# A change to a kernel

A Trainium2 kernel in raw Bass. Each change is traced through the code before it is run; then its result is given, and at the end why.

## The inputs

From the reference program:

~~~python
D_MODEL = 1024
BATCH = 1
SEQ = 256
DEPTH = 1
MEM_LEN = 256
D_CONV = D_MODEL
CONV_KERNEL = 31
D_SHORT = D_MODEL
SHORT_KERNEL = 3
D_POOL = D_MODEL
POOL_WINDOWS = (2, 4, 8, 16)
N_POOL_GROUPS = 4
POOL_GROUP = D_POOL // N_POOL_GROUPS
N_BRANCHES = 3
D_IN_PROJ = 2 * D_CONV + 3 * D_SHORT + D_POOL + N_BRANCHES * D_MODEL
N_XHEADS = 4
XHEAD_DIM = D_MODEL // N_XHEADS
N_EXPERTS = 32
TOP_K = 4
D_EXPERT = D_MODEL
SWIGLU_LIMIT = 7.0
SWIGLU_ALPHA = 1.702
EXPERT_BLOCK = 128
DEEPNORM_ALPHA = float((2 * DEPTH) ** 0.25)
DEEPNORM_BETA = float((8 * DEPTH) ** -0.25)
LN_EPS = 1e-5
DEPTH_2 = 2
HEAD_DIM = 64
N_SB_HEADS = 8
N_MOBA_HEADS = 8
N_ATT_HEADS = N_SB_HEADS + N_MOBA_HEADS
ATT_W = N_ATT_HEADS * HEAD_DIM
SB_QBLOCK = 128
MOBA_BLOCK = 256
MOBA_TOPK = 3
MOBA_QBLOCK = 32
N_RET_HEADS = 4
RET_DK = D_MODEL // N_RET_HEADS
RET_DV = 2 * RET_DK
RET_QK_W = N_RET_HEADS * RET_DK
RET_V_W = N_RET_HEADS * RET_DV
RET_CHUNK = 128
D_FF = -(-8 * D_MODEL // 768) * 256
def setup_inputs(seed=0):
    out = dict(first_inputs(seed))
    for name, value in second_inputs(seed + 1).items():
        if name != "x":
            out[name + "_2"] = value
    return out
def setup_inputs(seed=0):
    import zlib
    import numpy as np
    out = dict(_drawn_inputs(seed))
    spreads = {}
    factors = {'mem_ln_g': 4.962,
     'mem_ln_b': 2.891,
     'ln_a_b': 4.214,
     'b_a_out': 3.791,
     'b_gu': 8.0,
     'b_down': 8.0,
     'ret_gn_2': 2.883}
    for name, (base, spread) in spreads.items():
        noise = np.random.default_rng([zlib.crc32(name.encode()), seed]).standard_normal(out[name].shape)
        drawn = base * np.exp(spread * noise) if base else spread * noise
        out[name] = __import__('jax').numpy.asarray(drawn.astype(out[name].dtype))
    for name, factor in factors.items():
        out[name] = (out[name] * factor).astype(out[name].dtype)
    return out
~~~

## The kernel

This version passes the check below. Parts that the changes do not touch are left out, as marked.

~~~python
from contextlib import ExitStack
import concourse.bass as bass
import numpy as np
from concourse import mybir
F32 = mybir.dt.float32
F32R = mybir.dt.float32r
I32 = mybir.dt.int32
U32 = mybir.dt.uint32
ALU = mybir.AluOpType
ACT = mybir.ActivationFunctionType
AX_X = mybir.AxisListType.X
P = 128
D = 1024
T = 256
DC = D // P
TT = T // P
COLS = 512
RING = 4
HIGHS = 3
ERING = 6
HALF = COLS // 2
# ... lines 22 to 26 left out
NEXP, TOPK = 32, 4
CAP = 64
# ... lines 29 to 37 left out
ADA_SETS = (range(0, 12), range(12, 14), range(14, 16), range(16, 24))
ADA_SUMS = len(ADA_SETS[3])
# ... lines 40 to 44 left out
PARAMS = [("b_in", 72), ("conv_a_w", TAPS_A * DC), ("conv_b_w", TAPS_B * DC), ("mem_ln_g", DC), ("mem_ln_b", DC),
          ("conv_a_b", DC), ("ln_a_g", DC), ("ln_a_b", DC), ("b_a_out", DC), ("pool_scale", DC), ("ln1_g", DC),
          ("ln1_b", DC), ("ln2_g", DC), ("ln2_b", DC), ("c_2", DC),
          ("norm_gains_2", 4 * DC), ("ret_gn_2", 16), ("ada_b_2", 96), ("b_gu", NEXP * 16)]
# ... lines 49 to 53 left out
CONST1 = [("ident", P), ("later", P), ("before", P), ("slot", P), ("band", len(WINDOWS) * BAND), ("router_b", NEXP)]
# ... lines 55 to 73 left out
class Plan:
    def __init__(self):
        self.tiles = []
# ... lines 77 to 81 left out
        self.loaded = [0] * RING
        self.stops = []
        self.shift = 0
    def tile(self, parts):
        t = Tile(parts)
        t.n = len(self.tiles)
        t.slot = (t.n + self.shift) % RING
        self.loaded[t.slot] += 16 * len(parts) - (0 if t.n else 16)
        t.loaded = self.loaded[t.slot]
        self.tiles.append(t)
# ... lines 92 to 94 left out
    def block(self, parts, rows=D, token=False, before_last=None, by_half=False):
# ... lines 96 to 100 left out
        for k0 in range(0, rows, D):
            k1 = min(k0 + D, rows)
# ... lines 103 to 120 left out
        for j, g in enumerate(b.groups):
            last = b.units[-1] if token else b.units[-2 + j]
            self.done[g], self.unit_of[g] = last.done - (1 - j if token else 0), last.n
# ... lines 124 to 136 left out
def build_program(nc, a, consts1, consts2, decay, params, rows, out):
    with ExitStack() as ctx:
# ... lines 139 to 141 left out
        def sem(name):
            if name not in sems:
                sems[name] = ctx.enter_context(nc.semaphore(name))
            return sems[name]
        bank = [ctx.enter_context(nc.psum_tensor(f"bank{i}", [P, 512], F32)) for i in range(4)]
        pair = [ctx.enter_context(nc.psum_tensor(f"pair{i}", [P, 1024], F32)) for i in range(2)]
        bank += [pair[i // 2][:, 512 * (i % 2):512 * (i % 2 + 1)] for i in range(4)]
        heads2 = [p[:, :].rearrange("p (b n) -> p b n", b=2)[:, :, 0:384] for p in reversed(pair)]
        ring = [sb(f"ring{i}", [P, DC, COLS]) for i in range(ERING)]
        slot_bytes = DC * COLS * 4
        ring_at = nc.sbuf_base - ERING * slot_bytes
        def alias(name, shape, offset):
            return nc.alloc_sbuf_tensor_at(name, shape, F32R, offset=offset)
        ring_low = [alias(f"ring_low{i}", [P, DC, COLS], ring_at + i * slot_bytes) for i in range(RING)]
        w_high = [alias(f"w_high{i}", [P, DC, HALF], ring_at + RING * slot_bytes + i * slot_bytes // 2) for i in range(2)]
        w_high.append(sb("w_high2", [P, DC, HALF], F32R))
# ... lines 158 to 163 stand in the diff
        arena_r = alias("arena_r", [P, 9 * DC * T], arena_at)
        a_pad = sb("a_pad", [P, DC, T + TAPS_A - 1])
        cv_pad = sb("cv_pad", [P, DC, T + TAPS_B - 1])
        par = sb("par", [P, NPARAM])
        c1 = sb("c1", [P, NC1])
        ones = sb("ones", [P, P])
        ones_at = sb("ones_at", [P, 32 + ADA_SUMS - 1])
        eps = sb("eps", [P, 3])
        rstd = sb("rstd", [P, T])
        small = sb("small", [P, 64])
        silu_c = sb("silu_c", [P, 32 * DC + ADA_WIDTH - 1])
        rows4 = sb("rows4", [P, ADA_WIDTH])
# ... lines 176 to 187 left out
        ident = k1("ident")
# ... lines 189 to 204 left out
        O_SIG, O_GB, O_GC, O_V, O_POOL, O_G = D, 2 * D, 3 * D, 4 * D, 5 * D, 6 * D
# ... lines 206 to 212 left out
        def ada_tiles(n):
            for _ in range(n):
# ... lines 215 to 221 left out
                elif i < ADA_SETS[3].start:
# ... lines 223 to 239 left out
        for i in range(2):
            plan_gate("c", 2 * D, i)
            branch_out["c", i] = Block()
            branch_out["c", i].groups = plan_products(2)
        for i in range(2):
            plan_gate("b", D, i)
# ... lines 246 to 280 left out
        N1, PRODUCTS1, UNITS1 = len(plan.tiles), plan.products, len(plan.units)
# ... lines 282 to 291 left out
        ak.append(plan.block([(qkv_w, D, 512)]))
        av.append(plan.block([(qkv_w, 2 * D, 512)], token=True))
        aq.append(plan.block([(qkv_w, 512, 512)]))
        ak.append(plan.block([(qkv_w, D + 512, 512)]))
# ... lines 296 to 298 left out
        av.append(plan.block([(qkv_w, 2 * D + 512, 512)], token=True))
# ... lines 300 to 324 left out
        turn_h.append(plan.turn())
        rq = [plan.block([(ret_w, 512 * i, 512)]) for i in range(2)]
        rk = [plan.block([(ret_w, D + 512 * i, 512)]) for i in range(2)]
        rv = [plan.block([(ret_w, 2 * D + 512 * i, 512)], token=True) for i in range(4)]
        rg, ret_turn = [], []
        for i in range(RH):
            rg.append(plan.block([(ret_w, 4 * D + 512 * i, 512)]))
            ret_turn.append(plan_products(2))
        ro = [plan.block([(a["ret_w_o_2"][0], 512 * i, 512)], rows=2 * D, token=True, by_half=i == 1) for i in range(2)]
        plan_feed_forward(1)
        plan.stop()
        loaded = [sem(f"loaded{i}") for i in range(RING)]
        evac = [sem(f"evacuated{i}") for i in range(BANKS)]
        last_of = {plan.tiles[n].slot: n for n in range(N1)}
        first_slots = sorted(last_of, key=last_of.get)
        SPARE, UNDER, FRONT = ERING, ERING + 1, ERING + 2
        flat = [ring[k][:, :, :].rearrange("p c n -> p (c n)") for k in range(ERING)]
        flat += [spare[:, :, :].rearrange("p j n -> p (j n)"), arena[:, 6 * DC * T:8 * DC * T], arena[:, 0:2 * DC * T]]
        gu_held = [f.rearrange("p (k n) -> p k n", k=2) for f in flat]
        down_held = [f.rearrange("p (k n) -> p k n", k=4) for f in flat]
        held_loaded = [sem(f"expert_loaded{i}") for i in range(len(flat))]
        steady = first_slots + [RING, RING + 1]
        def taken(e, part):
            return (6 * e + part - 2 if part < RING else 6 * e + part + 4) if not isinstance(e, int) or e else (
                part if part < RING else part + 4)
        first_held = [UNDER, SPARE, RING + 1] + first_slots + [RING, FRONT]
        steady_from = NEXP // 2
        first_tiles = sorted((taken(e, part), e, part) for e in range(steady_from + 1) for part in range(6))
        first_tiles = first_tiles[0:taken(steady_from + 1, 0)]
        places, loads, held_by, extra, step = {}, [0] * len(flat), {}, 0, 0
        for n, e, part in first_tiles:
            while first_held[step % len(first_held)] >= ERING and extra == EXTRA_USES:
                step += 1
            b = first_held[step % len(first_held)]
            step, extra = step + 1, extra + (b >= ERING)
            loads[b] += 1
            places[e, part] = b, loads[b], held_by.get(b)
# ... lines 362 to 373 stand in the diff
                return b, n + behind[b]
            return steady[part], e
        last_slots = first_slots[0:2]
        def at(t):
            return ring[t.slot]
        def ahead(g):
            u = plan.unit_of[g]
            return min([u + HIGHS - 1] + [stop for stop in plan.stops if stop >= u])
        def raw_part(u):
            if u.token:
                return at(u.tile)[:, u.k_in:u.k_in + u.kc, :]
            return at(u.tile)[:, 0:u.kc, u.j * HALF:(u.j + 1) * HALF]
        def low_part(u):
# ... lines 387 to 389 left out
        def high_part(u):
            high = w_high[u.n % HIGHS]
            if u.token:
                return high[:, :, :].rearrange("p c n -> p (c n)").rearrange("p (k n) -> p k n", n=COLS)[:, 0:u.kc, :]
# ... lines 394 to 402 left out
        def row(t):
# ... lines 404 to 408 left out
        xg_s, xgT = cut(e0, 512), cut(e0 + 512, 512).rearrange("p (h c j) -> p h c j", h=2, c=4)
# ... lines 410 to 420 left out
        bdown = cv_pad[:, :, :].rearrange("p c t -> p (c t)")[:, RH * T:RH * T + D]
# ... lines 422 to 429 left out
        MAXIT = T // CAP * NEXP
# ... lines 431 to 467 left out
        ada_sums = beside[:, 0:2 * D].rearrange("p (s n) -> p s n", s=4)
        lent = beside.rearrange("p (k n) -> p k n", k=DC)
        cv_flat = cv_pad[:, :, :].rearrange("p c t -> p (c t)")
        early_sums = [cv_flat[:, RH * T:RH * T + COLS], cv_flat[:, RH * T + COLS:RH * T + 2 * COLS], ada_acc,
                      c2[:, NC2 + 256:NC2 + 256 + COLS], ada_acc]
# ... lines 473 to 480 left out
        row_end = cut(17408, D)
        gate_row, gate_diag = beside[:, 2 * D:3 * D], beside[:, 3 * D:4 * D]
        gated = [cut(DC * T + 512 * i, 512) for i in range(2)]
        junk, sums = cut(DC * T + 1024, D), small[:, 0:4]
# ... lines 485 to 527 left out
        def cols(name):
            return lambda c: pc(name, c)
        n_conv = Norm(conv, sq, conv, cols("ln_a_g"), cols("ln_a_b"), ones, 0)
        def mcol(layer, j):
            return lambda c: mod[:, 48 * layer + DC * j + c:48 * layer + DC * j + c + 1]
        def scol(k):
            return lambda c: gscale[:, DC * k + c:DC * k + c + 1]
        t_mem = Turn(turn_mem, mem_tok, cols("mem_ln_g"), cols("mem_ln_b"), memT)
        t_1 = Turn(turn_1, tokens(8), cols("ln1_g"), cols("ln1_b"), x1T)
        t_2 = Turn(turn_2, tokens(8), cols("ln2_g"), cols("ln2_b"), x2T)
        inv_diag = [k1("before"), k1("slot")]
        t_h = [Turn(turn_h[k], x_tok, scol(k), mcol(k // 2, 3 * (k % 2)), big(6), inv_diag) for k in range(4)]
        def turned_part(t, i, h):
            g = t.block.groups[2 * i + h]
            return g, [(t.dst[:, 4 * h + k, P * i:P * (i + 1)], bank[g % BANKS][:, P * k:P * (k + 1)], 4 * h + k)
                       for k in range(4)]
        block = ctx.enter_context(nc.Block())
# ... lines 545 to 551 stand in the diff
                rows_k, chunks_k = slice(512 * k, 512 * (k + 1)), slice(4 * k, 4 * (k + 1))
                sp.dma_start(xT[:, chunks_k, :],
                             a["xT"][rows_k, :].rearrange("(c p) t -> p c t", p=P)).then_inc(sem(f"x_in{k}"), 16)
                sp.dma_start(ring[plan.tiles[0].slot][:, chunks_k, first_col:first_col + HALF],
                             first[rows_k, :].rearrange("(k p) n -> p k n", p=P)).then_inc(sem(f"first_cols{k}"), 16)
            def load_tile(t):
                if t.n >= RING and not N1 <= t.n < N1 + RING:
                    for name, value in plan.tiles[t.n - RING].freed:
                        sp.wait_ge(sem(name), value)
                for w, at_col, kc in t.parts[0 if t.n else 1:]:
                    if w is None:
                        sp.dma_start(ring[t.slot][:, :, 0:256],
                                     a["pool_w"][0].rearrange("g (k p) n -> p (g k) n", p=P)).then_inc(loaded[t.slot], 16)
                    else:
# ... lines 566 to 574 stand in the diff
                else:
                    sp.dma_start(down_held[b], down_rows(e if row is None else row, part - RING)).then_inc(
                        held_loaded[b], 16)
            first_home = {places[e, part][0]: (e, part) for _, e, part in reversed(first_tiles)
                          if places[e, part][2] is None}
            def first_tile(b):
                e, part = first_home[b]
                expert_tile(e, part, b)
            load_tile(plan.tiles[0])
            sp.dma_start(par[:, :], params).then_inc(sem("par_in"), 16)
            for t in plan.tiles[1:4]:
                load_tile(t)
            sp.dma_start(mem_tok, a["mem"].rearrange("(i p) f -> p i f", p=P)).then_inc(sem("mem_in"), 16)
# ... lines 588 to 594 left out
            for t in plan.tiles[4:N1]:
                if t.n == xv[1].units[0].tile.n + 1:
                    sp.wait_ge(sem("mixed"), 12)
                    sp.dma_start(rows_1, rows[:, 0:2 * D]).then_inc(sem("rows_in"), 16)
# ... lines 599 to 613 left out
                if t.n == xo[1].units[0].tile.n:
# ... lines 615 to 617 left out
                    first_tile(RING + 1)
                    sp.wait_ge(sem("x_scores"), XHEADS)
                    sp.dma_start(rows_2, rows[:, 2 * D:4 * D]).then_inc(sem("rows_in"), 16)
            sp.wait_ge(sem("x_split"), s_attn[2])
            sp.dma_start(rw, a["router_w"][0].rearrange("(k p) e -> p k e", p=P)).then_inc(sem("router_in"), 16)
            sp.dma_start(bdown[0:NEXP, :], a["b_down"][0]).then_inc(sem("router_in"), 16)
            for slot in first_slots:
                for name, value in plan.tiles[last_of[slot]].freed:
                    sp.wait_ge(sem(name), value)
                first_tile(slot)
            sp.wait_ge(sem("mm_done"), xo[1].units[1].done)
            first_tile(RING)
            sp.wait_ge(sem("tok_ready"), TT * (t_2.n + 1))
            first_tile(FRONT)
# ... lines 632 to 648 stand in the diff
                sp.dma_start(down_held[slot][:, 0:part, :],
                             down_rows(NEXP - 1, k)[:, 0:part, :]).then_inc(held_loaded[slot], 16)
            sp.dma_start(down_held[last_slots[1]][:, 2:4, :], down_rows(NEXP - 1, 1)[:, 2:4, :]).then_inc(sem("last_rows"), 16)
            sp.wait_ge(sem("m_gather"), rest + 2)
            sp.dma_start(rows_3, rows[:, 4 * D:6 * D]).then_inc(sem("rows_in"), 16)
            for t in plan.tiles[N1:]:
                if t.n < N1 + RING:
                    k = first_slots.index(t.slot)
                    sp.wait_ge(sem("tiles_taken"), taken(rest + 1, k) + (7 if t.slot in last_slots else 1))
                if t.n == down[1][0].units[0].tile.n:
                    sp.wait_ge(sem("ret_split"), RH)
                    sp.dma_start(row_end, rows[:, 6 * D:7 * D]).then_inc(sem("rows_in"), 16)
# ... lines 661 to 668 left out
        def _(pe):
# ... lines 670 to 678 left out
            def feature(b, x, units=(0, 1, 2, 3, 4, 5), turned=None):
                for u in [b.units[i] for i in units if i < len(b.units)]:
# ... lines 681 to 684 left out
                    if turned and u is b.units[0]:
# ... lines 686 to 716 left out
            def token(b, x, ready=None, units=(0, 1, 2, 3, 4, 5)):
                steps = [(b.units[k], i) for k in units if k < len(b.units) for i in range(TT)]
                if b.by_half and b.units[-1] is steps[-1][0]:
                    a0, a1, b0, b1 = steps[-4:]
                    steps[-4:] = [a0, b0, a1, b1]
                for u, i in steps:
# ... lines 723 to 727 left out
                    for k in range(u.kc):
# ... lines 729 to 731 left out
                        if i == 0 and ready is not None:
                            name, before, chunks = ready
                            pe.wait_ge(sem(name), before + kk // chunks + 1)
# ... lines 735 to 738 left out
            def turn(t, between=None):
                for i in range(TT):
# ... lines 741 to 743 left out
                    for h in range(2):
                        turned = open_group(t.block.groups[2 * i + h])
                        for k in range(4):
# ... lines 747 to 750 left out
                            else:
                                mm = pe.transpose(dst, x, ident)
# ... lines 753 to 768 left out
            def ada_product(i):
                s = [i in members for members in ADA_SETS].index(True)
                j, last = i - ADA_SETS[s].start, i == ADA_SETS[s].stop - 1
                arrived(ada[i])
                for k in range(DC):
                    o, at_col = 32 * (k % 4), 32 * k + ADA_WIDTH - 1 - j
                    mm = pe.matmul(ada_bank[s][o:o + 32, :], silu_c[:, at_col:at_col + 32], at(ada[i])[:, k, :],
                                   start=j == 0 and k < 4, stop=last and k >= 4, skip_group_check=True)
# ... lines 777 to 784 left out
            def ada_rows(h):
                last = h == ADA_SUMS // 4 - 1
                pe.wait_ge(sem("ones_at"), 1)
                pe.wait_ge(sem("ada_sum"), 4 * DC * (h + 1))
                for q in range(4):
                    at_col = ADA_SUMS - 1 - (4 * h + q)
                    mm = pe.matmul(ada_bank[3][32 * q:32 * q + 32, :], ones_at[:, at_col:at_col + 32], ada_sums[:, q, :],
                                   start=h == 0, stop=last, skip_group_check=True)
# ... lines 793 to 872 left out
            def x_turn(h):
                pe.wait_ge(sem("x_prob"), h + 1)
                for j in range(TT):
                    for i in range(TT):
                        mm = pe.transpose(bank[h][:, j * T + i * P:j * T + (i + 1) * P],
                                          half(prob[h])[:, i, j * P:(j + 1) * P], ident)
# ... lines 879 to 902 left out
            def logits(i):
                for g in turn_2.groups[2 * i:2 * i + 2]:
                    wait_evac(pe, g)
                for k in range(DC):
                    mm = pe.matmul(bank[5][:, i * NEXP:(i + 1) * NEXP], x2T[:, k, i * P:(i + 1) * P], rw[:, k, :],
# ... lines 908 to 914 left out
            pe.matmul(bank[3][:, 0:NEXP], k1("before"), mask[:, 0, :], start=True, stop=True)
            pe.matmul(bank[3][:, NEXP:2 * NEXP], ones[:, :], mask[:, 0, :], start=True, stop=False)
            pe.matmul(bank[3][:, NEXP:2 * NEXP], k1("before"), mask[:, 1, :], start=False,
                      stop=True).then_inc(sem("r_pos"), 1)
            pe.matmul(bank[2][:, 0:NEXP], ones[:, :], mask[:, 0, :], start=True, stop=False)
            pe.matmul(bank[2][:, 0:NEXP], ones[:, :], mask[:, 1, :], start=False, stop=True).then_inc(sem("r_totals"), 1)
            def gather(it, first=False):
                pe.wait_ge(sem("m_sel"), it + 1)
                for i in range(TT):
                    if first:
                        pe.wait_ge(sem("h_tok"), i + 1)
                    for o in range(2):
                        mm = pe.matmul(bank[4][64 * o:64 * o + 64, :], Ssel[i],
                                       h_tok[:, i, 512 * o:512 * o + 512], start=i == 0, stop=i == TT - 1)
                mm.then_inc(sem("m_gather"), 1)
# ... lines 930 to 948 stand in the diff
                for b in range(2):
                    pe.wait_ge(sem("m_gus"), it * 2 + (b + 1))
                    fours = gu_s[b].rearrange("p (m j) -> p j m", j=4)
                    for c in range(4):
                        mm = pe.transpose(bank[2 + b][:, c * P:(c + 1) * P], fours[:, c, :], ident)
                    mm.then_inc(sem("m_guturn"), 1)
            def turn_gates(e, dst=bank[5]):
                pe.wait_ge(sem("m_gsel"), e + 1)
# ... lines 957 to 966 stand in the diff
                        for o in range(2):
                            mm = pe.matmul(bank[7][64 * o:64 * o + 64, :], actT[:, k, :],
                                           down_held[b_in][:, j, 512 * o:512 * o + 512], start=k == 0, stop=k == DC - 1)
                    mm.then_inc(sem("tiles_taken"), 1)
            def down_last(e, t):
                s, loads_in = place(e, t)
# ... lines 973 to 979 stand in the diff
                    for o in range(2):
                        mm = pe.matmul(bank[1][64 * o:64 * o + 64, :], last_actT[:, k, :],
                                       down_held[s][:, j, 512 * o:512 * o + 512], start=k == 0, stop=k == DC - 1)
                mm.then_inc(sem("tiles_taken"), 1)
            def scatter(e):
                pe.wait_ge(sem("m_ys"), e + 1)
                pe.wait_ge(sem("m_gt"), e + 1)
                for q in range(4):
                    i, o = q // 2, 64 * (q % 2)
                    pe.matmul(bank[4 + q][:, :], GT[o:o + 64, i * P:(i + 1) * P], y_s[o:o + 64, :], start=True,
                              stop=True).then_inc(sem("m_scatter"), 1)
            def take_expert(it):
                pe.wait_ge(sem("m_xgT"), it + 1)
                expert_gate_up(it, (0, 1))
                pe.wait_ge(sem("m_acc"), it * 4)
                gather(it + 1)
                expert_gate_up(it, (2, 3))
                turn_inputs(it + 1)
            def finish_expert(e):
                turn_gates(e)
                down_proj(e)
# ... lines 1001 to 1007 left out
            expert_gate_up(0, range(RING))
            ada_reduce(0)
            pe.wait_ge(sem("r_gates"), 1)
            for i in range(TT):
                mm = pe.matmul(bank[5][0:NEXP, i * P:(i + 1) * P], gates[:, i, :], ident, start=True, stop=True)
# ... lines 1013 to 1018 left out
            pe.wait_ge(sem("m_acc"), 4)
            pe.wait_ge(sem("mod_ready"), 1)
            pe.wait_ge(sem("rounds_ready"), 1)
            n = pe.value_load(nrounds[0:1, 0:1], min_val=1, max_val=T // CAP)
            rest = pe.value_load(nrounds[0:1, 1:2], min_val=NEXP - 2, max_val=T // CAP * NEXP - 2)
            def round_of(e):
                take_expert(e + 1)
                finish_expert(e)
                turn_halves(e + 1)
                pe.wait_ge(sem("m_xgT"), e + 3)
                scatter(e)
            for e in range(rounds_out):
                round_of(e)
# ... lines 1032 to 1048 stand in the diff
            down_last(rest + 1, 1)
            pe.wait_ge(sem("m_acc"), rest * 4 + 8)
            scatter(rest + 1)
            def causal_out(dst, v_cols, probs, n_rows=P):
                pe.matmul(dst[:, 0:T], v_cols(0), probs[:, 0:T], start=True, stop=False)
                return pe.matmul(dst[:, P:T], v_cols(1), probs[:, T:T + P], start=False, stop=True)
            pe.wait_ge(sem("m_acc"), rest * 4 + 10)
            ada_product(12)
            turn(t_h[0], lambda: ada_product(13))
            def head_rows(j):
                return slice(HD * j, HD * j + HD)
            def sb_scores(p):
                wait_evac(pe, aq[0].groups[p // 2])
# ... lines 1062 to 1114 left out
            def soft_turn(m):
# ... lines 1116 to 1120 left out
                for j in range(2):
                    for i in range(3):
                        mm = pe.transpose(heads2[1][:, j, i * P:(i + 1) * P], soft[m % 2][:, j, i * P:(i + 1) * P], ident)
# ... lines 1124 to 1140 left out
            pe.wait_ge(sem("m_acc"), n * (4 * NEXP) + 4)
# ... lines 1142 to 1200 left out
            for b in rq + rk:
                feature(b, s_h[2], turned="h2" if b is rq[0] else None)
# ... lines 1203 to 1220 left out
            def ret_turned(h):
                pe.wait_ge(sem("gn_x"), h + 1)
                for q, g in enumerate(ret_turn[h]):
                    dst = open_group(g)
                    for ch in range(2):
                        for i in range(TT):
                            f = RV * h + P * (2 * q + ch)
                            mm = pe.transpose(dst[:, ch * T + i * P:ch * T + (i + 1) * P], ret_x[:, i, f:f + P], ident)
# ... lines 1229 to 1255 left out
        def _(act):
# ... lines 1257 to 1298 left out
            def sum_squares(i, o=None):
                adds[0] += 1
                act.wait_ge(sem("resid"), adds[0])
                if o is None:
# ... lines 1303 to 1306 left out
                if o == 0:
                    link(nc.scalar.activation(sums[:, i:i + 1], sums[:, i:i + 1], ACT.Identity, scale=1.0 / D,
                                              bias=eps[:, 1:2]))
            def rms_root(i, whole=False):
                stds[0] += 1
                nc.scalar.activation(inv[:, i:i + 1], sums[:, 2 + i:3 + i], ACT.Sqrt, scale=1.0 / D,
# ... lines 1313 to 1368 left out
            def norm_std(n):
# ... lines 1370 to 1372 left out
                nc.scalar.activation(rstd[:, :], bank[5][:, 0:T], ACT.Sqrt, scale=1.0 / D, bias=n.eps).then_inc(sem("ln_std"), 1)
# ... lines 1374 to 1397 left out
            for i, b in enumerate(glu):
                if i >= 2:
                    wait_evac(act, glu[i - 2].groups[1])
                group(b.groups[0], lambda ch, ps: nc.scalar.activation(
                    sg[i % 2][:, ch * T:(ch + 1) * T], ps, ACT.Sigmoid, bias=pc("b_in", O_SIG // P + 2 * i + ch)))
            high_until(units_of(cv[0])[1])
            for i, b in enumerate(cv):
                wait_evac(act, (glu[i + 2] if i < 2 else cv[i - 2]).groups[1])
                group(b.groups[0], lambda ch, ps: nc.scalar.activation(
                    sg[i % 2][:, ch * T:(ch + 1) * T], ps, ACT.Identity, bias=pc("b_in", O_GC // P + 2 * i + ch)))
            high_until(units_of(pi[0])[1])
            for i, b in enumerate(pi):
                for j, g in enumerate(b.groups):
                    group(g, lambda ch, ps: nc.scalar.activation(
                        pool_in[:, 4 * i + 2 * j + ch, :], ps, ACT.Identity,
                        bias=pc("b_in", O_POOL // P + 4 * i + 2 * j + ch)))
# ... lines 1414 to 1419 left out
            def branch_gates(name, k, i, off, dst):
                for j, g in enumerate(branch_gate[name, i].groups):
                    n = 4 * k + 2 * i + j
                    if n >= 2 and name != "a":
                        before = n - 2
                        wait_evac(act, branch_out["cb"[before // 4], before % 4 // 2].groups[before % 2])
                    group(g, lambda ch, ps: nc.scalar.activation(
                        dst[n % len(dst)][:, ch * T:(ch + 1) * T], ps, ACT.Sigmoid,
                        bias=pc("b_in", (O_G + off) // P + 4 * i + 2 * j + ch)))
            branch_gates("c", 0, 0, 2 * D, sg)
            wait_evac_all(act, gb)
            split_high("gate_b")
            branch_gates("c", 0, 1, 2 * D, sg)
            high_until(units_of(branch_gate["b", 0])[1])
            branch_gates("b", 1, 0, D, sg)
            highs_behind([branch_out["b", 0]])
            high_until(units_of(branch_gate["b", 1])[1])
            branch_gates("b", 1, 1, D, sg)
# ... lines 1438 to 1524 left out
            def rows_in(it):
                act.wait_ge(sem("m_gather"), it + 1)
                nc.scalar.activation(xg_s, bank[4][:, :], ACT.Copy).then_inc(sem("m_xg"), 1)
            def inputs_in(it):
                act.wait_ge(sem("m_xturn"), it + 1)
# ... lines 1530 to 1532 left out
            def halves_in(it):
                act.wait_ge(sem("tiles_taken"), taken(it, RING - 1) + 1)
                for b in range(2):
                    nc.scalar.activation(gu_s[b], bank[b][:, :], ACT.Copy).then_inc(sem("m_gus"), 1)
            def sigmoids(it):
                for b in range(2):
                    act.wait_ge(sem("m_gate"), it * 2 + (b + 1))
# ... lines 1540 to 1545 left out
            def outputs_in(e):
                act.wait_ge(sem("tiles_taken"), taken(e, RING + 1) + 1)
# ... lines 1548 to 1552 left out
            nc.scalar.activation(gateT[0:NEXP, :], bank[5][0:NEXP, 0:T], ACT.Copy).then_inc(sem("r_gateT_in"), 1)
# ... lines 1554 to 1558 left out
            rest = act.value_load(nrounds[0:1, 1:2], min_val=NEXP - 2, max_val=T // CAP * NEXP - 2)
            with act.Fori(0, rest) as e:
# ... lines 1561 to 1573 left out
            act.wait_ge(sem("tiles_taken"), taken(rest, RING + 1) + 3)
# ... lines 1575 to 1743 left out
        def _(dve):
# ... lines 1745 to 1765 left out
            def norm_centre(n):
                dve.wait_ge(sem("ln_mean"), n.c)
                V.scalar_tensor_tensor(out=n.src, in0=bcast(bank[4][:, 0:T], DC), scalar=-1.0 / D, in1=n.src, op0=ALU.mult,
# ... lines 1769 to 1832 left out
            def scale_diag(t, i):
                invert(i)
                V.tensor_scalar(t.scale[i], ident, inv[:, i:i + 1], None, ALU.mult).then_inc(sem("tok_ready"), 1)
# ... lines 1836 to 1860 left out
            def add_tokens(t, blocks, op):
                for o, b in enumerate(blocks):
# ... lines 1863 to 1871 left out
                    if t is t_1 and o == 0:
                        early_sum(8)
                if t is t_1:
# ... lines 1875 to 1898 left out
            def affine(i, src, row, dst, scale=None):
                sl = src[:, i, :]
                g, b = row[:, 0:D], row[:, D:2 * D]
                if scale is None:
# ... lines 1903 to 1923 left out
            for i, b in enumerate(glu):
# ... lines 1925 to 1930 left out
                for ch in range(2):
                    ins = V.scalar_tensor_tensor(out=a_pad[:, 2 * i + ch, TAPS_A - 1:],
                                                 in0=bank[g % BANKS][:, ch * T:(ch + 1) * T],
                                                 scalar=pc("b_in", 2 * i + ch),
# ... lines 1935 to 1970 left out
            for i, b in enumerate(cv):
# ... lines 1972 to 1975 left out
                gated_by(b.groups[1], b.groups[0], lambda ch, ps: V.scalar_tensor_tensor(
                    out=cv_pad[:, 2 * i + ch, TAPS_B - 1:], in0=ps, scalar=pc("b_in", O_V // P + 2 * i + ch),
# ... lines 1978 to 1984 left out
            V.tensor_reduce(rows4[:, :], ident.rearrange("p (g i) -> p i g", g=4)[:, 0:ADA_WIDTH, :], AX_X, ALU.add).then_inc(sem("rows4"), 1)
            for i, b in enumerate(gb):
                for j, n in enumerate(units_of(b)):
# ... lines 1988 to 1991 left out
                    for ch in range(2):
                        ins = V.scalar_tensor_tensor(out=gate_b[:, c + ch, :], in0=bank[g % BANKS][:, ch * T:(ch + 1) * T],
                                                     scalar=pc("b_in", O_GB // P + c + ch), in1=conv_b[:, c + ch, :],
# ... lines 1995 to 2111 left out
            def select(it):
                for i in range(TT):
                    ins = V.tensor_scalar(Ssel[i], slot[:, 0:CAP], pos_of[:, i, bass.ds(it, 1)], None, ALU.is_equal)
# ... lines 2115 to 2117 left out
            link(V.tensor_tensor(lg, bank[5][:, 0:2 * NEXP].rearrange("p (i e) -> p i e", i=2),
                                 k1("router_b", NEXP).rearrange("p (o e) -> p o e", o=1).to_broadcast([P, 2, NEXP]),
# ... lines 2120 to 2127 left out
            for k in range(TOPK):
                for i in range(TT):
                    if k == 0:
                        ins = V.tensor_scalar(mask[:, i, :], k1("slot", NEXP), idxf[:, i, 0:1], None, ALU.is_equal)
                    else:
                        ins = V.scalar_tensor_tensor(out=mask[:, i, :], in0=k1("slot", NEXP),
# ... lines 2134 to 2140 left out
            V.tensor_tensor(h_tok[:, 1, :], t_2.src[:, 1, :], rows_2[:, 0:D], ALU.mult).then_inc(sem("h_gain"), 1)
            dve.wait_ge(sem("r_pos"), 1)
            link(V.scalar_tensor_tensor(out=posr, in0=bank[3][:, 0:2 * NEXP].rearrange("p (i e) -> p i e", i=2),
                                        scalar=-FAR, in1=mask, op0=ALU.add, op1=ALU.mult))
            def positions(r):
                return V.tensor_scalar(pos_of[:, :, NEXP * r:NEXP * (r + 1)], posr, FAR - r * CAP, None, ALU.add)
# ... lines 2147 to 2149 left out
            V.tensor_tensor(h_tok[:, 1, :], h_tok[:, 1, :], rows_2[:, D:2 * D], ALU.add).then_inc(sem("h_tok"), 1)
            dve.wait_ge(sem("r_totals"), 1)
            V.tensor_reduce(cmax[:, 0:1], bank[2][:, 0:NEXP], AX_X, ALU.max).then_inc(sem("r_count"), 1)
# ... lines 2153 to 2162 left out
            for r in range(T // CAP):
                V.tensor_copy(gate_of[:, :, NEXP * r:NEXP * (r + 1)], gates)
# ... lines 2165 to 2170 left out
            link(V.tensor_scalar(over[:, 1:2], over[:, 0:1], float(NEXP), -2.0, ALU.mult, ALU.add))
# ... lines 2172 to 2182 left out
            def select_gated(it):
                for i in range(TT):
                    ins = V.tensor_scalar(Gsel[i], slot, pos_of[:, i, bass.ds(it, 1)], gate_of[:, i, bass.ds(it, 1)],
                                          ALU.is_equal, ALU.mult)
                ins.then_inc(sem("m_gsel"), 1)
            def activate(it, b, dst=actT):
# ... lines 2189 to 2191 left out
                e = it % NEXP
                bias = par[:, bass.ds(e * 16 + (PCOL["b_gu"] + 8 * b), 8)].rearrange(
                    "p (c o) -> p c o", o=1).to_broadcast([P, 8, CAP])
                dve.wait_ge(sem("m_guturn"), it * 2 + (b + 1))
                V.tensor_tensor(tv, bank[2 + b][:, :].rearrange("p (c j) -> p c j", c=8), bias,
                                ALU.add).then_inc(sem("m_vec"), 1)
                dve.wait_ge(sem("m_vec"), it * 6 + (3 * b + 1))
                V.tensor_scalar(gate, gate, LIMIT, None, ALU.min).then_inc(sem("m_gate"), 1)
                V.tensor_scalar(up, up, LIMIT, -LIMIT, ALU.min, ALU.max).then_inc(sem("m_vec"), 1)
                dve.wait_ge(sem("m_vec"), it * 6 + (3 * b + 2))
                dve.wait_ge(sem("m_gate"), it * 2 + (b + 1))
                V.scalar_tensor_tensor(out=up, in0=up, scalar=1.0, in1=gate, op0=ALU.add,
                                       op1=ALU.mult).then_inc(sem("m_vec"), 1)
                dve.wait_ge(sem("m_vec"), it * 6 + (3 * b + 3))
                dve.wait_ge(sem("m_sig"), it * 2 + (b + 1))
# ... lines 2207 to 2216 left out
            rest = dve.value_load(nrounds[0:1, 1:2], min_val=NEXP - 2, max_val=T // CAP * NEXP - 2)
            with dve.Fori(0, rest) as e:
# ... lines 2219 to 2237 left out
            g3, b3 = rows_3[:, 0:D], rows_3[:, D:2 * D]
# ... lines 2239 to 2256 left out
            def gate_diags(n, layer, j, name):
# ... lines 2258 to 2261 left out
                for c in range(DC):
                    ins = V.tensor_scalar(gate_diag[:, c * P:(c + 1) * P], ident, mcol(layer, j)(c), None, ALU.mult)
# ... lines 2264 to 2384 left out
            def add_gated(n, blocks, then, last=False):
                for o, b in enumerate(blocks):
                    for i, g in enumerate(b.groups):
# ... lines 2388 to 2393 left out
                        if o and i and not last:
# ... lines 2395 to 2398 left out
                if last:
# ... lines 2400 to 2516 left out
        def _(pool):
# ... lines 2518 to 2522 left out
            for rows in (slice(NEXP, 2 * NEXP), slice(2 * NEXP, P)):
                G.memset(bdown[rows, :], 0.0)
                G.memset(gateT[rows, :], 0.0).then_inc(sem("rest_zero"), 1)
def _columns(v):
    return np.ascontiguousarray(np.asarray(v).reshape(-1, P).T)
def _windows(w):
    s, t = np.arange(P)[:, None], np.arange(P)[None, :]
    inside = (s <= t) & (s > t - w)
    later = s > P + np.arange(WINDOWS[-1])[None, :] - w
    return np.concatenate([inside / np.minimum(t + 1, w) - (s == t), inside / w - (s == t), later / w], axis=1)
def _constants():
    i = np.arange(P)
    t = np.arange(T)
    one = {
        "ident": np.eye(P),
        "later": (i[:, None] > i[None, :]),
        "before": (i[:, None] < i[None, :]),
        "slot": np.tile(np.arange(CAP), (P, 2)),
        "band": np.concatenate([_windows(w) for w in WINDOWS], axis=1),
    }
    def angles(d, rows):
        inv = np.float32(10000.0) ** (-np.arange(0, d, 2, dtype=np.float32) / np.float32(d))
        return (t.astype(np.float32)[None, :] * inv[rows][:, None]).astype(np.float32)
    ret, rope = angles(XD, i), angles(HD, i % (HD // 2))
    swap = np.zeros((P, P))
# ... lines 2548 to 2552 left out
    two = {
        "ret_cos": np.cos(ret), "ret_sin": np.sin(ret), "rope_cos": np.cos(rope), "rope_sin": np.sin(rope),
        "swap": swap, "strict": (i[:, None] < i[None, :]), "causal": np.where(i[None, :] <= i[:, None], 0.0, NEG),
    }
    diff = t[None, :] - i[:, None]
    gamma = np.log(1.0 - 2.0 ** (-5.0 - np.arange(RH)))
    decay = [np.where(diff >= 0, np.exp(g * np.maximum(diff, 0)), 0.0) * XD ** -0.5 for g in gamma]
    return one, two, np.concatenate(decay, axis=1).astype(np.float32)
WEIGHTS = ["w_in", "w_a_out", "w_b_out", "pool_w", "w_mix_out", "w_xq", "w_xk", "w_xv", "w_xo", "router_w", "w_gu",
           "w_down", "b_down", "ada_w_2", "att_w_qkv_2", "att_w_o_2", "ret_w_in_2", "ret_w_o_2",
           "ffn_w_gate_up_2", "ffn_w_down_2"]
def kernel(**inputs):
    from concourse import bacc
    from concourse.bass_utils import run_bass_kernel_spmd
    arrays = {name: np.ascontiguousarray(inputs[name]) for name in WEIGHTS}
    arrays["xT"] = np.ascontiguousarray(np.asarray(inputs["x"])[0].T)
    arrays["x"], arrays["mem"] = (np.ascontiguousarray(np.asarray(inputs[name])[0]) for name in ("x", "mem"))
# ... lines 2570 to 2576 stand in the diff
    arrays["consts1"] = np.concatenate([one[name] for name, _ in CONST1], axis=1).astype(np.float32)
    arrays["consts2"] = np.concatenate([two[name] for name, _ in CONST2], axis=1).astype(np.float32)
    arrays["decay"] = decay
    nc = bacc.Bacc("TRN2", target_bir_lowering=False, num_devices=1, dynamic_dma_scratch_size=512)
    aps = {name: nc.dram_tensor(name, v.shape, mybir.dt.from_np(v.dtype), kind="ExternalInput").ap()
           for name, v in arrays.items()}
    out = nc.dram_tensor("out", (T, D), F32, kind="ExternalOutput").ap()
    build_program(nc, aps, aps["consts1"], aps["consts2"], aps["decay"], aps["params"], aps["rows"], out)
    r = run_bass_kernel_spmd(nc, [arrays], core_ids=[0])
    return np.ascontiguousarray(r.results[0]["out"])[None]
~~~

## The check

Each version is built for the chip and then run in the instruction-level simulator with its race detector on. The run must end, and the outputs must be finite and agree with the reference within bounds. A version can fail by a data race, a semaphore race, a deadlock, NaN or inf, wrong values, a read of memory that it has not written, or a refusal by the build. The simulator fills memory that was never written with NaN and refuses most reads of bytes that still belong to an earlier tile.

## Change 1, to the kernel above

~~~diff
--- before.py
+++ after.py
@@ -158,6 +158,8 @@
         router_f = nc.alloc_sbuf_tensor_at("router_f", [P, DC * HALF], F32, offset=nc.sbuf_base - DC * HALF * 4)
         x_high, x_low = (alias(n, [P, DC, T], ring_at + (RING + 1) * slot_bytes + i * slot_bytes // 2)
                          for i, n in enumerate(("x_high", "x_low")))
+        wide = [nc.alloc_sbuf_tensor_at(f"wide{i}", [P, 2 * DC * COLS], F32, offset=ring_at + 2 * i * slot_bytes)
+                for i in range(ERING // 2)]
         spare = sb("spare", [P, 2, 2 * D])
         arena = sb("arena", [P, 9 * DC * T])
         arena_at = nc.sbuf_base - 9 * DC * T * 4
@@ -362,12 +364,16 @@
             held_by[b] = n
         def is_steady(e, part):
             return places[e, part][0] == steady[part] and taken(e, part) - places[e, part][2] == 6
-        rounds_out = min(e for e in range(steady_from) if all(
+        rounds_out = 1 + min(e for e in range(steady_from) if all(
             is_steady(m, part) for m in range(e + 2, steady_from) for part in range(RING)) and all(
             is_steady(m, part) for m in range(e + 1, steady_from) for part in (RING, RING + 1)))
         behind = [0] * len(flat)
-        for part, b in enumerate(steady):
-            behind[b] = steady_from - 1 - places[steady_from - 1, part][1]
+        for part in range(0, 6, 2):
+            behind[steady[part]] = steady_from - 1 - places[steady_from - 1, part][1]
+        def is_wide(e, part):
+            return e > rounds_out - part // RING
+        halves_held = [len([1 for (e, part), place in places.items() if place[0] == b and not is_wide(e, part)])
+                       for b in range(ERING)]
         def place(e, part):
             if isinstance(e, int):
                 b, n = places[e, part][0:2]
@@ -545,7 +551,7 @@
         @block.sync
         def _(sp):
             first, first_col, _ = plan.tiles[0].parts[0]
-            for b in steady:
+            for b in steady[0::2]:
                 if behind[b]:
                     sp.sem_inc(held_loaded[b], 16 * behind[b])
             for k in range(2):
@@ -566,9 +572,18 @@
                         sp.dma_start(ring[t.slot][:, 0:kc, at_col:at_col + w.shape[1]],
                                      w.rearrange("(k p) n -> p k n", p=P)).then_inc(loaded[t.slot], 16)
             def gu_rows(e, k):
-                return a["w_gu"][0][e, 2 * P * k:2 * P * (k + 1), :].rearrange("(p k) n -> p k n", p=P)
+                rows_e = a["w_gu"][0][e, COLS * (k // 2):COLS * (k // 2 + 1), :].rearrange("(p k) n -> p k n", p=P)
+                return rows_e[:, 2 * (k % 2):2 * (k % 2) + 2, :]
             def down_rows(e, k):
-                return a["w_down"][0][e, 4 * P * k:4 * P * (k + 1), :].rearrange("(p k) n -> p k n", p=P)
+                return a["w_down"][0][e, :, :].rearrange("(p k) n -> p k n", p=P)[:, 4 * k:4 * k + 4, :]
+            def wide_tile(e, part, row=None):
+                row = e if row is None else row
+                if part < RING:
+                    w = a["w_gu"][0][row, COLS * (part // 2):COLS * (part // 2 + 1), :]
+                else:
+                    w = a["w_down"][0][row, :, :]
+                sp.dma_start(wide[steady[part] // 2][:, :], w.rearrange("(p k) n -> p (k n)", p=P)).then_inc(
+                    held_loaded[steady[part]], 16)
             def expert_tile(e, part, b, row=None):
                 if part < RING:
                     sp.dma_start(gu_held[b], gu_rows(e if row is None else row, part)).then_inc(held_loaded[b], 16)
@@ -632,17 +647,26 @@
             for n, e, part in first_tiles:
                 b, _, before = places[e, part]
                 if before is not None and n < taken(rounds_out + 2, 0):
-                    sp.wait_ge(sem("tiles_taken"), before + 1)
-                    expert_tile(e, part, b)
+                    if not is_wide(e, part):
+                        sp.wait_ge(sem("tiles_taken"), before + 1)
+                        expert_tile(e, part, b)
+                    elif part % 2:
+                        sp.wait_ge(sem("tiles_taken"), before + 1)
+                        wide_tile(e, part - 1)
             sp.wait_ge(sem("rounds_ready"), 1)
             rest = sp.value_load(nrounds[0:1, 1:2], min_val=NEXP - 2, max_val=T // CAP * NEXP - 2)
-            with sp.Fori(rounds_out, rest) as e:
-                for part in range(RING):
-                    sp.wait_ge(sem("tiles_taken"), taken(e + 2, part) - 5)
-                    expert_tile(e + 2, part, steady[part], (e + 2) % NEXP)
-                for part in (RING, RING + 1):
-                    sp.wait_ge(sem("tiles_taken"), taken(e + 1, part) - 5)
-                    expert_tile(e + 1, part, steady[part], (e + 1) % NEXP)
+            with sp.Fori(rounds_out + 1, rest) as e:
+                for part in (0, 2):
+                    sp.wait_ge(sem("tiles_taken"), taken(e + 1, part) - 4)
+                    wide_tile(e + 1, part, (e + 1) % NEXP)
+                sp.wait_ge(sem("tiles_taken"), taken(e, RING) - 4)
+                wide_tile(e, RING, e % NEXP)
+            for part in range(RING):
+                sp.wait_ge(sem("tiles_taken"), taken(rest + 1, part) - 5)
+                expert_tile(rest + 1, part, steady[part], NEXP - 1)
+            for part in (RING, RING + 1):
+                sp.wait_ge(sem("tiles_taken"), taken(rest, part) - 5)
+                expert_tile(rest, part, steady[part], NEXP - 2)
             for k, slot in enumerate(last_slots):
                 sp.wait_ge(sem("tiles_taken"), taken(rest + 1, k) + 1)
                 part = 4 - 2 * k
@@ -930,19 +954,25 @@
             def turn_inputs(it):
                 pe.wait_ge(sem("m_xg"), it + 1)
                 for c in range(4):
-                    pairs_of = xg_s[:, 2 * P * (c // 2):2 * P * (c // 2 + 1)].rearrange("p (m j) -> p j m", j=2)
-                    mm = pe.transpose(bank[6][:, c * P:(c + 1) * P], pairs_of[:, c % 2, :], ident)
+                    fours_of = xg_s.rearrange("p (m j) -> p j m", j=4)
+                    mm = pe.transpose(bank[6][:, c * P:(c + 1) * P], fours_of[:, c, :], ident)
                 mm.then_inc(sem("m_xturn"), 1)
-            def expert_gate_up(it, tiles):
+            def tile_landed(it, part, last):
+                b_in, loads_in = place(it, part)
+                if isinstance(it, int) or part % 2 == 0:
+                    pe.wait_ge(held_loaded[b_in], loads_in * 16)
+                elif last:
+                    pe.wait_ge(held_loaded[b_in], 16 * (halves_held[b_in] + 1))
+                return b_in
+            def expert_gate_up(it, tiles, last=False):
                 for n in tiles:
-                    b_in, loads_in = place(it, n)
-                    pe.wait_ge(held_loaded[b_in], loads_in * 16)
+                    b_in = tile_landed(it, n, last)
                     for j in range(2):
                         k = 2 * n + j
                         for b in range(2):
                             for o in range(2):
                                 mm = pe.matmul(bank[b][64 * o:64 * o + 64, :], xgT[:, k // 4, k % 4, :],
-                                               gu_held[b_in][:, j, D * o + 512 * b:D * o + 512 * b + 512],
+                                               gu_held[b_in][:, j, D * o:D * (o + 1)].rearrange("p (m q c) -> p q m c", q=2, c=4)[:, b, :, :],
                                                start=k == 0, stop=k == DC - 1)
                     mm.then_inc(sem("tiles_taken"), 1)
             def turn_halves(it):
@@ -957,10 +987,9 @@
                 for i in range(TT):
                     mm = pe.transpose(dst[:, i * P:(i + 1) * P], Gsel[i], ident)
                 mm.then_inc(sem("m_gturn"), 1)
-            def down_proj(e, tiles=(0, 1)):
+            def down_proj(e, tiles=(0, 1), last=False):
                 for t in tiles:
-                    b_in, loads_in = place(e, RING + t)
-                    pe.wait_ge(held_loaded[b_in], loads_in * 16)
+                    b_in = tile_landed(e, RING + t, last)
                     pe.wait_ge(sem("m_act"), e * 2 + (1 + t))
                     for j in range(4):
                         k = 4 * t + j
@@ -973,7 +1002,7 @@
                 pe.wait_ge(sem("m_act"), e * 2 + (1 + t))
                 for j in range(4):
                     if j == 0:
-                        pe.wait_ge(held_loaded[s], (loads_in + 1) * 16)
+                        pe.wait_ge(held_loaded[s], (halves_held[s] + 2) * 16 if t else (loads_in + 1) * 16)
                     elif t and j == 2:
                         pe.wait_ge(sem("last_rows"), 16)
                     k = 4 * t + j
@@ -1032,17 +1061,17 @@
             with pe.Fori(rounds_out, rest) as e:
                 round_of(e)
             pe.wait_ge(sem("m_xgT"), rest + 2)
-            expert_gate_up(rest + 1, (0, 1))
+            expert_gate_up(rest + 1, (0, 1), True)
             pe.wait_ge(sem("m_acc"), rest * 4 + 4)
             pe.wait_ge(sem("rest_zero"), 2)
             for q in range(4):
                 bias_rows(q)
-            expert_gate_up(rest + 1, (2, 3))
+            expert_gate_up(rest + 1, (2, 3), True)
             pe.wait_ge(sem("b_acc"), 4)
             turn_gates(rest)
-            down_proj(rest, (0,))
+            down_proj(rest, (0,), True)
             turn_halves(rest + 1)
-            down_proj(rest, (1,))
+            down_proj(rest, (1,), True)
             turn_gates(rest + 1, bank[0])
             down_last(rest + 1, 0)
             scatter(rest)
@@ -2570,7 +2599,7 @@
     arrays["rows"] = np.ascontiguousarray(np.tile(
         np.concatenate([np.asarray(inputs[name]).reshape(-1) for name in ROWS]), (P, 1)))
     cols = {name: _columns(inputs[name]) for name, _ in PARAMS if name != "b_gu"}
-    cols["b_gu"] = np.asarray(inputs["b_gu"])[0].reshape(NEXP, 2, 2, P, 4).transpose(3, 0, 2, 4, 1).reshape(P, -1)
+    cols["b_gu"] = np.asarray(inputs["b_gu"])[0].reshape(NEXP, 2, P, 2, 4).transpose(2, 0, 3, 4, 1).reshape(P, -1)
     arrays["params"] = np.ascontiguousarray(np.concatenate([cols[name] for name, _ in PARAMS], axis=1))
     one, two, decay = _constants()
     one["router_b"] = np.repeat(np.asarray(inputs["router_b"]), P, axis=0)
~~~

### Trace

1. The hunks in order.
   - `wide`: three F32 aliases [128, 8192] over ring slot pairs.
   - `rounds_out` grows by 1; `behind` covers parts 0, 2, 4 only; new `is_wide` and `halves_held`.
   - `sp.sem_inc` runs for `steady[0::2]` only.
   - `gu_rows` and `down_rows` get new row orders; new `wide_tile`.
   - The static loads and the SP loop use `wide_tile`; six half loads follow the loop.
   - `turn_inputs` takes fours instead of pairs; `tile_landed` replaces the waits; the gate/up moving operand becomes strided.
   - `down_last` and the tail calls get new counts; `b_gu` is repacked on the host.

2. Do the contraction rows still agree?
   - `gather` puts feature 512·o + col at partition 64·o + t of bank 4. `fours_of[:, c, :]` picks col 4m+c, so the transposed chunk (h, c) holds feature 512h+4m+c on partition m.
   - The weight row for n, j is 512·(n//2) + 4p + 2·(n%2) + j. With k=2n+j, h=k//4=n//2 and c=k%4=2·(n%2)+j.
   - For n=3, j=1: row 512+4p+3, and xgT h=1, c=3. They agree. The copy into `xgT` is left out, but its shape did not change.

3. Do the output columns agree with bias and down rows?
   - The moving operand splits 1024 columns as (m=128, q=2, c=4) and picks q=b. Bank column 4m+c then holds column D·o+8m+4b+c.
   - `turn_halves` takes column 4m+c to partition m, so activation k=4b+c holds feature 8m+k.
   - `b_gu` reshapes to (e, o, m, b, c) and transposes to (m, e, b, c, o): the same 8m+4b+c.
   - `down_rows` gives row 8p + 4·t + j with k=4t+j. All three agree, `bdown` has no such axis, and the final partial loads `[:, 0:part, :]` and `[:, 2:4, :]` slice the same view.

4. Is the strided operand legal? It has 128 partitions on dim 0, then steps 8 and 1 with counts 128 and 4, hence 512 moving elements, the TensorE limit. The output is 512 fp32, one 2 KiB bank, as the Trainium skill's PSUM page requires of one matmul. The element count agrees with the flat output.

5. Does a wide tile land where `gu_held` and `down_held` read?
   - `slot_bytes` is 8·512·4=16384; a wide tile is 8192·4=32768 bytes, two slots at `ring_at + 2*i*slot_bytes`.
   - Gate/up: 512 rows as (p, k=4), 4·2048=8192 elements. k=0,1 fill the even slot and k=2,3 the odd, matching halves n and n+1.
   - Down: 1024 rows as (p, k=8), 8·1024=8192; k=0..3 then 4..7. This matches.
   - The index `steady[part] // 2` needs `steady` to pair as (0,1) and (2,3) in some order. Parts 4 and 5 are slots 4 and 5, so `wide[2]` holds. `first_slots` is four consecutive slots in rotation; its start depends on N1 and the shift, whose planning lines are left out. Nothing printed contradicts an even start.

6. Which tiles are wide? Let r be the old `rounds_out` and R=r+1.
   - `is_wide(e, part)` is e>R for gate/up, so e≥r+2, and e>R-1 for down, so e≥r+1. These are exactly the ranges that `is_steady` demands, with a distance of 6 from the previous holder.
   - Static loads run while n < taken(R+2,0)=6R+10, so through gate/up R+1 (6R+4..6R+7) and down R (6R+8, 6R+9). One wide DMA is issued per pair, at the odd part, after `before + 1`; the even half's holder was taken one tile earlier.

7. Does the SP loop continue without a gap or overlap?
   - First trip e=R+1: gate/up R+2 and down R+1, directly after the static set. Last trip e=rest-1: gate/up rest and down rest-1.
   - The tail loads gate/up rest+1 and down rest as halves, with rows NEXP-1 and NEXP-2. As rest=32n-2, these rows are right; e % NEXP serves the middle.
   - The wait `taken(e+1, 0) - 4`: the odd half's previous holder has index taken(e+1,0)+1-6, so count -4 means it has completed. For part 2 and for RING the same sum holds. The half tail uses -5, also the holder's index plus one.

8. Does PE consume the same sequence?
   - Static e<R reads gate/up ≤R and down ≤R-1, all halves, with Python integers; `tile_landed` waits on each half at loads_in·16.
   - The PE loop from R to rest-1 reads gate/up R+1..rest and down R..rest-1, all wide. It waits only on the even semaphore. The odd slot is filled by that same DMA; the Trainium skill's DMA page says that the full 16 means all data landed, so an odd read after the even wait is ordered.

9. Are the counts right?
   - Even slot: a wide tile adds 16 once per expert as its half did, and `behind` still aligns expert e to count e. The tail half rest+1 makes (rest+1)·16, and `down_last` t=0 waits one more.
   - Odd slot: nothing is added by wide tiles, and `behind` is 0. `halves_held` counts only non-wide places, all of which are loaded, by `first_tile` or the static loop. The tail waits halves+1 for parts 1, 3 and 5. `down_last` t=1 on `steady[1]` waits halves+2: gate/up rest+1, then the partial down load. The last two rows use `last_rows`.
   - Can an increment reach a count too early? Each reload of a slot follows `tiles_taken` for its reader, which had waited on the earlier load, so two loads of one semaphore are not in flight together.

10. Can the coarser waits deadlock? The highest static wait is the odd down half of R: (6R+9)-6+1=6R+4 tiles, ending with down R-1, which PE runs in its static rounds on half tiles already issued. `rounds_ready` is awaited by PE before these rounds and by SP after the loads; SP loads nothing for it in that span. In the loop, down e waits for down e-1, which precedes gate/up e+1 in PE order; that gate/up is issued just before it. No cycle appears.

11. Do overlapping wide and half writes stay ordered? The half before a wide tile was waited on by PE, read, and counted in `tiles_taken`; SP waits on that count. The tail halves over a wide tile follow the same path for both slots.

12. Weighing: layout, counts, ordering and bounds close in the printed lines. The riskiest new access is PE's read of the odd slot without its own wait, closed by the even wait `pe.wait_ge(held_loaded[b_in], loads_in * 16)` on the single DMA filling both. What remains open is the slot parity from left-out planning lines; a misaligned start would overwrite a neighbouring slot. The forecast is a pass.

Verdict before the run: it passes the check (chance of passing: 78 in 100).

### Result

The version read memory that it had not written, or went out of bounds.

~~~text
RuntimeError: Attempt to read data for sbuf tensor ring2 (id: 8) accessed memory that's potentially conflicting with
  - wide1_59 (line 161, 
~~~

## Trying a fix

The message, cut after "line 161,", says that a read named `ring2` met bytes belonging to `wide1`. `wide1` starts at `ring_at + 2 * slot_bytes` and covers `ring2` and `ring3`. `wide_tile` writes through it, but PE still reads through `gu_held[b_in]`, whose base is `ring[k]`. The bytes are the intended ones; the tensor that owns them is not. The first such read is likely part 0 of expert `rounds_out + 1`, in the loop, with `steady[0]` equal to 2. The DMA line of `wide_tile` set this off. `down_held[b_in]` over `wide2` has the same slip. Loop reads need views of `wide`; static rounds and `last` calls need the `flat` views, since their halves are written there. Redirecting the write cannot do: one DMA fills two ring tensors.

~~~diff
--- before.py
+++ after.py
@@ -344,4 +344,6 @@
         flat += [spare[:, :, :].rearrange("p j n -> p (j n)"), arena[:, 6 * DC * T:8 * DC * T], arena[:, 0:2 * DC * T]]
         gu_held = [f.rearrange("p (k n) -> p k n", k=2) for f in flat]
+        gu_wide = [w[:, :].rearrange("p (k n) -> p k n", k=4) for w in wide]
+        down_wide = [w[:, :].rearrange("p (k n) -> p k n", k=8) for w in wide]
         down_held = [f.rearrange("p (k n) -> p k n", k=4) for f in flat]
         held_loaded = [sem(f"expert_loaded{i}") for i in range(len(flat))]
@@ -968,4 +970,6 @@
                 for n in tiles:
                     b_in = tile_landed(it, n, last)
+                    half_at = 2 * (n % 2)
+                    held = gu_held[b_in] if isinstance(it, int) or last else gu_wide[b_in // 2][:, half_at:half_at + 2, :]
                     for j in range(2):
                         k = 2 * n + j
@@ -973,5 +977,5 @@
                             for o in range(2):
                                 mm = pe.matmul(bank[b][64 * o:64 * o + 64, :], xgT[:, k // 4, k % 4, :],
-                                               gu_held[b_in][:, j, D * o:D * (o + 1)].rearrange("p (m q c) -> p q m c", q=2, c=4)[:, b, :, :],
+                                               held[:, j, D * o:D * (o + 1)].rearrange("p (m q c) -> p q m c", q=2, c=4)[:, b, :, :],
                                                start=k == 0, stop=k == DC - 1)
                     mm.then_inc(sem("tiles_taken"), 1)
@@ -991,4 +995,5 @@
                 for t in tiles:
                     b_in = tile_landed(e, RING + t, last)
+                    held = down_held[b_in] if isinstance(e, int) or last else down_wide[b_in // 2][:, 4 * t:4 * t + 4, :]
                     pe.wait_ge(sem("m_act"), e * 2 + (1 + t))
                     for j in range(4):
@@ -996,5 +1001,5 @@
                         for o in range(2):
                             mm = pe.matmul(bank[7][64 * o:64 * o + 64, :], actT[:, k, :],
-                                           down_held[b_in][:, j, 512 * o:512 * o + 512], start=k == 0, stop=k == DC - 1)
+                                           held[:, j, 512 * o:512 * o + 512], start=k == 0, stop=k == DC - 1)
                     mm.then_inc(sem("tiles_taken"), 1)
             def down_last(e, t):
~~~

Every loop read now names the tensor that `wide_tile` wrote, and every static or tail read names the tensor of its half load. The views reach the same addresses, so space, semaphore counts and DMA order stay as they were. The `ring2` and `wide1` pair fits an even start of `first_slots`. What remains is a fault hidden behind the first, such as a semaphore race at the change from wide tiles back to halves. Chance of passing: 82 in 100.

The patched version ran through, but was refused by a rule of the check.

~~~text
negative_wait: it waits on a semaphore against a negative constant, or a register that may be negative, for which a chip waits for ever: leave such a wait out: ['SP_tmp_344']
~~~

### A second try, on top of the first

The run shows that the first fault is gone: the patched version ran through. The check now refuses a second fault which it hid. `SP_tmp_344` is an SP register used as a wait count that may be negative. Change 1's tail line `taken(rest + 1, part) - 5` gives 6*(rest + 1) + part - 2 - 5, which is 6*rest - 1 for part 0. The real `rest` is at least `NEXP - 2`, so no run has a negative count; likely the rule counts a register from zero. The loop counts are 6*e, 6*e + 2 and 6*e + 4, and the other tail counts start at 6*rest. Only part 0 falls below zero at `rest` = 0. The repair must keep that wait at least as late. Part 1's count, 6*rest, does so, one taken tile later.

~~~diff
--- before.py
+++ after.py
@@ -665,5 +665,5 @@
                 wide_tile(e, RING, e % NEXP)
             for part in range(RING):
-                sp.wait_ge(sem("tiles_taken"), taken(rest + 1, part) - 5)
+                sp.wait_ge(sem("tiles_taken"), taken(rest + 1, max(part, 1)) - 5)
                 expert_tile(rest + 1, part, steady[part], NEXP - 1)
             for part in (RING, RING + 1):
~~~

Part 0 now waits for 6*rest tiles, which takes in gate/up parts 0 and 1 of expert `rest`, so its previous bytes are certainly taken. PE takes those two from a wide tile issued inside the SP loop, before the tail, so the later wait cannot close a cycle. Loads keep their order and counts. The risk is that the named register belongs to another expression, since the message gives no line. Chance of passing: 88 in 100.

The patched version passed the check.

The run confirms both patches together, though not on a chip. The message does not say which expression `SP_tmp_344` was, but the last patch changed part 0's count alone and the refusal went away, so it was that count. The last patch only quiets the check, and it adds more order than needed: `rest` is at least 30, so 6*rest - 1 is never negative. Part 0's load no longer overlaps PE's read of part 1 of expert `rest`.

## Why change 1 failed

The ownership rule comes from the check, "a read of bytes that still belong to an earlier tile". Earlier, each expert tile was written and read through views of one `flat[b]`. On a chip the addresses agree and the even wait covers the whole DMA, so the code points to the checker alone objecting; not run on a chip. The first patch reads the same addresses under the other name, so it too only satisfies the checker. The second rule refuses a wait register that may be negative; the old loop's counts, from 6*e + 5, stayed positive.

The trace in hindsight. Step 5 went wrong. It asked "Does a wide tile land where `gu_held` and `down_held` read?" and answered by bytes only. It assumed that equal addresses suffice, without asking under which name the bytes were written and read. Steps 8 and 11 settled order in time, which holds but does not answer ownership, and step 12 repeated that as the closing line for the riskiest access.

Two printed lines showed it: `flat = [ring[k][:, :, :]...` beside `sp.dma_start(wide[steady[part] // 2][:, :], ...`, together with the stated ownership rule.

A recount of the tile indices and semaphore counts in steps 6, 7, 9 and 10 finds them right for the real `rest`. Step 7 approved the tail's -5 as the holder's index plus one but did not write it out as 6*rest - 1 for part 0, the one count whose form can fall below zero; the run's second refusal fits it. The slot parity that step 12 left open was no fault: the patched version keeps `steady[part] // 2` and passes.

To carry over. When a change adds an alias over existing buffers and writes through it, trace each later read of those bytes to the tensor name it uses; under this checker a matching address and a correct semaphore wait do not make most reads under the old name acceptable until the bytes are written again under that name. Also write out each new register-held wait count and ask whether its form can fall below zero; here the stated lower bound of `rest` did not keep the check from refusing it.
